# A change to a kernel

A Trainium2 kernel in Tile. Each change is traced through the code before it is run; then its result is given, and at the end why.

## The inputs

From the reference program:

~~~python
D_MODEL = 2048
BATCH = 1
SEQ = 256
DEPTH = 1
CTX_LEN = 256
GRID_W = 64
EPS = 1e-6
N_MOD = 6
CONV_DIM = 2048
CONV_WIDTH = 31
DN_HEADS = 16
DN_DK = 128
DN_DV = 128
DN_QK = DN_HEADS * DN_DK
DN_V = DN_HEADS * DN_DV
SHORT_CONV = 5
CHUNK = 64
PEER_HEADS = 8
PEER_KEYS = 128
PEER_EXPERTS = PEER_KEYS * PEER_KEYS
PEER_QDIM = 256
PEER_HALF = PEER_QDIM // 2
PEER_TOPK = 16
PEER_BLOCK = 128
COL_GLU = 2 * CONV_DIM
COL_QKV = 2 * DN_QK + DN_V
COL_Z = DN_V
COL_AB = 4 * DN_HEADS
COL_BR = 2 * D_MODEL
IN_COLS = COL_GLU + COL_QKV + COL_Z + COL_AB + COL_BR
kernel_name = 'hybrid_conv_gdn_peer_prefix_dit'
_drawn_inputs = setup_inputs
def setup_inputs(seed: int = 0) -> dict:
    key = jax.random.key(seed)
    ks = jax.random.split(key, 28)
    f32 = jnp.float32
    D = D_MODEL
    def nrm(k, shape, scale):
        return jax.random.normal(k, shape, f32) * scale
    dt = jnp.exp(jax.random.uniform(ks[14], (DEPTH, 2, DN_HEADS), f32,
                                    float(np.log(1e-3)), float(np.log(1e-1))))
    return {
        'x': nrm(ks[0], (BATCH, SEQ, D), 1.0),
        'c': nrm(ks[1], (BATCH, D), 1.0),
        'ctx': nrm(ks[2], (BATCH, CTX_LEN, D), 1.0),
        'c_ctx': nrm(ks[3], (D,), 1.0),
        'w_mod': nrm(ks[4], (DEPTH, D, N_MOD * D), 0.5 * D ** -0.5),
        'b_mod': nrm(ks[5], (DEPTH, N_MOD * D), 0.02),
        'norm1_g': 1.0 + nrm(ks[6], (DEPTH, D), 0.05),
        'norm2_g': 1.0 + nrm(ks[7], (DEPTH, D), 0.05),
        'w_in': nrm(ks[8], (DEPTH, D, IN_COLS), D ** -0.5),
        'conv_w': nrm(ks[9], (DEPTH, CONV_WIDTH, CONV_DIM), CONV_WIDTH ** -0.5),
        'conv_b': nrm(ks[10], (DEPTH, CONV_DIM), 0.02),
        'conv_ln_g': 1.0 + nrm(ks[11], (DEPTH, CONV_DIM), 0.05),
        'conv_ln_b': nrm(ks[12], (DEPTH, CONV_DIM), 0.02),
        'w_conv_out': nrm(ks[13], (DEPTH, CONV_DIM, D), CONV_DIM ** -0.5),
        'dn_short_w': nrm(ks[15], (DEPTH, SHORT_CONV, COL_QKV), SHORT_CONV ** -0.5),
        'dn_a_log': jnp.log(jax.random.uniform(ks[16], (DEPTH, 2, DN_HEADS), f32, 1.0, 16.0)),
        'dn_dt_bias': dt + jnp.log(-jnp.expm1(-dt)),
        'dn_norm_g': 1.0 + nrm(ks[17], (DEPTH, DN_DV), 0.05),
        'w_dn_out': nrm(ks[18], (DEPTH, DN_V, D), DN_V ** -0.5),
        'w_out': nrm(ks[19], (DEPTH, D, D), D ** -0.5),
        'peer_w_q': nrm(ks[20], (DEPTH, D, PEER_HEADS * PEER_QDIM), D ** -0.5),
        'peer_key1': nrm(ks[21], (DEPTH, PEER_HEADS, PEER_KEYS, PEER_HALF), PEER_HALF ** -0.5),
        'peer_key2': nrm(ks[22], (DEPTH, PEER_HEADS, PEER_KEYS, PEER_HALF), PEER_HALF ** -0.5),
        'peer_u': nrm(ks[23], (DEPTH, PEER_EXPERTS, D), D ** -0.5),
        'peer_v': nrm(ks[24], (DEPTH, PEER_EXPERTS, D), PEER_HEADS ** -0.5),
        'final_g': 1.0 + nrm(ks[25], (D,), 0.05),
    }
def setup_inputs(seed=0):
    import zlib
    import numpy as np
    out = dict(_drawn_inputs(seed))
    spreads = {}
    factors = {'ctx': 3.62,
     'c_ctx': 5.771,
     'b_mod': 3.448,
     'norm1_g': 4.549,
     'norm2_g': 15.256,
     'conv_b': 37.259,
     'conv_ln_g': 40.247,
     'conv_ln_b': 64.0,
     'dn_norm_g': 7.417}
    for name, (base, spread) in spreads.items():
        noise = np.random.default_rng([zlib.crc32(name.encode()), seed]).standard_normal(out[name].shape)
        drawn = base * np.exp(spread * noise) if base else spread * noise
        out[name] = jnp.asarray(drawn.astype(out[name].dtype))
    for name, factor in factors.items():
        out[name] = (out[name] * factor).astype(out[name].dtype)
    return out
~~~

## The kernel

This version passes the check below. Parts that the changes do not touch are left out, as marked.

~~~python
import heapq
import itertools
from contextlib import ExitStack
import numpy as np
import concourse.bass as bass
import concourse.tile as tile
from concourse import mybir
from concourse._compat import with_exitstack
F32 = mybir.dt.float32
F32R = mybir.dt.float32r
F16 = mybir.dt.float16
I32 = mybir.dt.int32
U32 = mybir.dt.uint32
U16 = mybir.dt.uint16
AF = mybir.ActivationFunctionType
ALU = mybir.AluOpType
AX = mybir.AxisListType
PSUM = bass.MemoryType.PSUM
DRAM = bass.MemoryType.DRAM
P = 128
D = 2048
T = 256
NCH = D // P
H = 16
PH = 8
NK = 128
TOPK = 16
EPS = 1e-6
GRID_W = 64
ROWS = T // GRID_W
CW = 31
GRP = 8
NGRP = NK // GRP
LAG = 6
RAW = 4
LOOK = {"a0": 0, "a1": 1, "a": 2, "b": 3, "b2": 3, "b3": 3, "u": 3, "c": 3}
SPLIT = {"a0": "P", "a1": "VP", "a": "P", "b": "PPPV", "b2": "PV", "b3": "PPPPV", "u": "PVP", "c": "VVVP"}
GLU_A = 8
Z_AT = (1, 4)
GAP = dict(N=1, C0=3, C=3, P0=1, Pv=3, Pk=4, Pq=3, Pn=2, PG=3, PA=3, PD=3, Pat=2, Pkh=2, Pkl=1,
           L0=4, LX=4, LY=4, F0=5, FX=5, FY=5, FZ=2, IT=4, E=4, Z1=5, Z2=5,
           Sv=2, Sr=4, Sn=4, SS=4, So=3, Ss=1, Sf=1, Sa=2, Sg=5, So2=3,
           M=11.5, M0=1.75, MT=3, V=1.75, VS=3, LN=1.5, NW=1, W=7, D=24, RT=4, RC=6, RB=7, H0=32, HP=12, G0=4)
C_ID, C_ONE, C_IO, C_TF, C_TB, C_SF, C_SB, C_BD, C_IC = 0, 128, 256, 384, 512, 640, 768, 896, 1024
C_LC = 1056
C_LF = C_LC + 2 * 5 * 32
C_END = C_LF + 2 * 2 * 128
QTR = 512
M_LAG = 5
MODS = [(v, at, QTR) for at in range(0, 2048, QTR) for v in (1, 0)]
MODS_2 = [(v, at, 1024) for v in (2, 4, 3, 5) for at in (0, 1024)]
Q_BM, Q_N1, Q_N2, Q_CB, Q_LG, Q_LB, Q_FG, Q_GN = 0, 96, 112, 128, 144, 160, 176, 192
Q_SW = 193
Q_C = Q_SW + 48 * 5
Q_AL = Q_C + 32
Q_DT = Q_AL + 32
Q_CW = Q_DT + 32
Q_END = Q_CW + NCH * CW
def constants():
    i = np.arange(P)
    r, c = i[:, None], i[None, :]
# ... lines 62 to 70 left out
    for s in range(7):
        low = ((r >> (s + 1)) == (c >> (s + 1))) & (((r >> s) & 1) == 1) & (((c >> s) & 1) == 0)
        for d, m in enumerate((low, low.T)):
            if s < 5:
                for b in range(4):
                    at = C_LC + (d * 5 + s) * 32
                    f[32 * b:32 * b + 32, at:at + 32] = m[32 * b:32 * b + 32, 32 * b:32 * b + 32]
            else:
                at = C_LF + (d * 2 + s - 5) * P
                f[:, at:at + P] = m
    f[:, C_IO:C_IO + P] = c
    return f
TAGS_A = {
# ... lines 84 to 88 left out
ALIAS_A = {"sq": "De", "ms": "Gs", "rs": "Zf", "acc": "Lg", "abT": "Lg", "g5": "S", "ab": "kts", "al": "vts", "js": "jp", "ht": "at", "row": "De", "ua": "zt", "ut": "zt"}
TAGS_B = {"sm": (1024, 12), "oh": (512, 8), "row": (2048, 1), "slots": (3072, 1), "cw": (2048, 1)}
def tagged(pool, shape, dt, name, tag, tags):
    n = {F32: 4, F32R: 4, F16: 2, U32: 4}[dt]
    for d in shape[1:]:
        n *= d
    assert n <= tags[tag][0], (name, tag, n)
    return pool.tile(shape, dt, name=name, tag=tag, bufs=tags[tag][1])
def chk(t):
    return t.rearrange("p (c t) -> p c t", t=P)
def bc(ap, axis, shape):
    return ap.unsqueeze(axis).to_broadcast(shape)
@with_exitstack
def body(ctx: ExitStack, tc: tile.TileContext, a: dict, out: bass.AP, dbg=None):
    nc = tc.nc
    dbg = dbg or {}
    cst = ctx.enter_context(tc.tile_pool(name="cst", bufs=1))
    strm = ctx.enter_context(tc.tile_pool(name="strm", bufs=2))
    big = ctx.enter_context(tc.tile_pool(name="big", bufs=8))
    dram = ctx.enter_context(tc.tile_pool(name="dram", bufs=1, space=DRAM))
    god = dram.tile([P, H, T], F32, name="god")
    def unit(name, dt=F32, pool=None):
        return (pool or big).tile([P, 8, T], dt, name=name, tag="u8")
    cur = {"phase": "a"}
    raws, parts, made = [], [], [0, 0]
    todo, serial, now = [], itertools.count(), [0]
    def raw_load(src, name="raw"):
        raw = strm.tile([P, 1024], F32, name=name, tag="raw", bufs=RAW)
        if len(src.shape) == 3:
            raw = raw.rearrange("p (j n) -> p j n", j=src.shape[1])
        nc.sync.dma_start(raw, src)
        return raw
    def source(key):
        if key[0] == "peer_v":
            n = key[2]
            return [a["peer_v"][key[1], n // 2][:, 1024 * (n % 2):1024 * (n % 2) + 1024]]
        return [a[key[0]][key[1]][:, 1024 * u:1024 * u + 1024] for u in range(2)]
    nh = dbg.get("heads", H)
    heads = []
    for h in range(nh):
        heads += [64 + h] + ([78 + h] if h >= 2 else []) + [48 + h, 32 + h]
    order = list(heads)
    for n in range(NCH):
        order += [80 + nh - 2 + i for i, at in enumerate(Z_AT) if at == n] + [n, 16 + n]
    order = [("w_in", nt) for nt in order]
    for n in range(NCH):
        order += [("w_in", 112 + n), ("w_dn_out", n)]
    order += [("w_in", 96 + n) for n in range(NCH)]
    order += [(w, n) for w in ("w_conv_out", "w_out", "w_q") for n in range(NCH)]
    together = [[("w_in", 64), ("w_in", 48), ("w_in", 32)],
                [("w_conv_out", n) for n in range(2)], [("w_q", n) for n in range(2)]]
    order += [("peer_u", n) for n in range(LAG * GRP)]
    for g in range(NGRP):
        if 0 < g <= NGRP - LAG:
            order += [("peer_u", (g + LAG - 1) * GRP + n) for n in range(GRP)]
        order += [("peer_v", g, n) for n in range(NCH)]
    if dbg.get("stop") == 1:
        order = [("w_in", nt) for nt in heads + [78 + nh, 0, 1, 2, 3, 4, 79 + nh, 0, 1, 2, 3, 4]]
    srcs = []
    for key in order:
        group = [t for t in together if key in t]
        if not group:
            srcs += [(key, src) for src in source(key)]
        elif key == group[0][0]:
            srcs += [(k, source(k)[u]) for u in range(2) for k in group[0]]
    def load():
        while len(raws) < LOOK[cur["phase"]] and made[0] < len(srcs):
            key, src = srcs[made[0]]
            raws.append((key, raw_load(src)))
            made[0] += 1
    def prep():
        if not raws:
            return
        key, raw = raws.pop(0)
        hi = strm.tile([P, 1024], F32R, name="whi", tag="whi", bufs=3)
        lo = strm.tile([P, 1024], F32R, name="wlo", tag="wlo", bufs=3)
        nc.scalar.copy(hi, raw)
        order = SPLIT[cur["phase"]]
        eng = nc.gpsimd if order[made[1] % len(order)] == "P" else nc.vector
        made[1] += 1
        eng.tensor_tensor(lo, raw, hi.bitcast(F32), ALU.subtract)
        load()
        parts.append((key, hi.rearrange("p (c n) -> p c n", n=P), lo.rearrange("p (c n) -> p c n", n=P)))
    def mm3(ps, wh, wl, ah, al, start, stop):
        nc.tensor.matmul(ps, wh, ah, start=start, stop=False)
        nc.tensor.matmul(ps, wh, al, start=False, stop=False)
        nc.tensor.matmul(ps, wl, ah, start=False, stop=stop)
    def advance(t, g):
        wait = next(g, None)
        if wait is not None:
            heapq.heappush(todo, (t + wait, next(serial), g))
    def start(g):
        advance(now[0], g)
    def step():
        t, _, g = heapq.heappop(todo)
        now[0] = max(now[0], t)
        advance(t, g)
    def drain():
        while todo:
            step()
    def tick():
        now[0] += 1
        while todo and todo[0][0] <= now[0]:
            step()
    def products(keys, acts, sink, first):
        pss = [[cur["psg"].tile([P, T], F32, name="ps_p", tag="g") for _ in acts] for _ in keys]
        halves = 1 if keys[0][0] == "peer_v" else 2
        for u in range(halves):
            ws = [parts.pop(0) for _ in keys]
            assert [w[0] for w in ws] == keys, (ws, keys)
            for c in range(8):
                for ps, (_, wh, wl) in zip(pss, ws):
                    for p_, (ah, al) in zip(ps, acts):
                        mm3(p_, wh[:, c, :], wl[:, c, :], ah[u][:, c, :], al[u][:, c, :],
                            u == 0 and c == 0, u == halves - 1 and c == 7)
                        tick()
            for _ in keys:
                prep()
        for k, ps in enumerate(pss):
            start(sink(first + k, ps))
    def product(key, acts, sink):
        products([key], acts, lambda _, ps: sink(ps), 0)
    def whole(g):
        while True:
            try:
                next(g)
            except StopIteration as e:
                return e.value
    pf = cst.tile([P, Q_CW], F32, name="pf")
    nc.scalar.dma_start(pf, a["params"][:, :Q_CW])
    cc = cst.tile([P, 3, P], F32, name="cc")
    nc.scalar.dma_start(cc, a["consts"][:, C_ID:C_ID + 3 * P].rearrange("p (a b) -> p a b", b=P))
    ident, ones, iota = cc[:, 0, :], cc[:, 1, :], cc[:, 2, :]
    modL = cst.tile([P, 6, NCH], F32, name="modL")
    modC = cst.tile([P, 2, NCH], F32, name="modC")
    def mod_stream(mods, depth):
        seq = [(v, at, w, r) for v, at, w in mods for r in range(0, D, P * 1024 // w)]
        tiles = []
        def following():
            if not seq and cur["phase"] == "a0":
                cur["phase"] = "a"
                load()
            while len(tiles) <= depth and seq:
                v, at, w, r = seq.pop(0)
                src = a["w_mod"][r:r + P * 1024 // w, v * D + at:v * D + at + w]
                tiles.append(raw_load(src.rearrange("(j p) n -> p j n", p=P)))
            return tiles.pop(0)
        return following
    def mod_part(v, at, w, sc, alloc, psum_tile, following, gap):
        n, tall, wide = w // 4, 1024 // w, w // 512
        ps = psum_tile("ps_mod")[:, :n]
        for c in range(0, NCH, tall):
            raw = following()
            for j in range(tall):
                for g in range(4):
                    nc.tensor.matmul(ps[32 * g:32 * g + 32, :], sc[:, c + j, :], raw[:, j, g * n:(g + 1) * n],
                                     start=(c + j == 0), stop=(c + j == NCH - 1), tile_position=(0, 32 * g))
            yield gap
        row = alloc([P, T], tag="row", name="modrow")[:, :n]
        nc.vector.tensor_copy(row, ps)
        yield GAP['MT']
        tr = psum_tile("ps_modt")[:, :n].rearrange("p (j n) -> p j n", j=wide)
        for j in range(wide):
            nc.tensor.transpose(tr[:, j, :], row[:, j * P:(j + 1) * P], ident)
        cols = tr.rearrange("p j (g r) -> p g j r", r=32)
        q, qn = at // P, w // P
        for r, dst in ((0, modL), (1, modC)):
            if r == 0 or v < 2:
                nc.vector.tensor_tensor(dst[:, v, q:q + qn].rearrange("p (g j) -> p g j", j=wide), cols[:, :, :, r],
                                        pf[:, Q_BM + v * NCH + q:Q_BM + v * NCH + q + qn].rearrange(
                                            "p (g j) -> p g j", j=wide), ALU.add)
        yield GAP['MT']
    def newton_steps(x, shape, gap, tag="sm"):
        y, t = cur["work"](shape, tag=tag, name="rsy"), cur["work"](shape, tag=tag, name="rst")
        nc.vector.tensor_scalar(y.bitcast(I32), x.bitcast(I32), -0.5, 1597463007.0, ALU.mult, ALU.add)
        yield gap
        for _ in range(3):
            nc.vector.tensor_tensor(t, y, y, ALU.mult)
            yield gap
            nc.vector.scalar_tensor_tensor(t, t, -0.5, x, ALU.mult, ALU.mult)
            yield gap
            nc.vector.scalar_tensor_tensor(y, t, 1.5, y, ALU.add, ALU.mult)
            yield gap
        return y
    def inverse_rms(acc):
        work, bank = cur["work"], cur["bank"]
        pt = bank("ps_tok")
        for k in range(2):
            nc.tensor.matmul(pt[:, k:k + 1], acc[:, k * P:(k + 1) * P], ones[:, 0:1], start=True, stop=True)
        ms = work([P, 2], tag="ms")
        nc.vector.tensor_scalar(ms, pt[:, 0:2], 1.0 / D, EPS, ALU.mult, ALU.add)
# ... lines 280 to 282 left out
        for k in range(2):
            nc.vector.tensor_scalar(dg[:, k, :], ident, y[:, k:k + 1], None, ALU.mult)
            nc.tensor.matmul(ps[:, k * P:(k + 1) * P], ones, dg[:, k, :], start=True, stop=True)
        return ps
    if True:
        pa = ExitStack()
        wk = pa.enter_context(tc.tile_pool(name="wk", bufs=2))
        psg = pa.enter_context(tc.tile_pool(name="psg", bufs=3, space=PSUM))
        psd = pa.enter_context(tc.tile_pool(name="psd", bufs=5, space=PSUM))
        def work(shape, dt=F32, tag="f2", bufs=None, name=None):
            return tagged(wk, shape, dt, name or tag, ALIAS_A.get(tag, tag), TAGS_A)
        def bank(name, tag="d"):
            return psd.tile([P, 512], F32, name=name, tag=tag, bufs={"d": 2, "s": 1, "p": 1, "m": 1}[tag])
        cur.update(work=work, psg=psg)
        man = tc.manual_schedule()
        man.__enter__()
        swh = pf[:, Q_SW:Q_SW + 240].rearrange("p (a b) -> p a b", b=5)
        nc.vector.tensor_scalar(pf[:, Q_SW:Q_SW + 240], pf[:, Q_SW:Q_SW + 240], 0.5, None, ALU.mult)
        sc = cst.tile([P, NCH, 32], F32, name="sc")
# ... lines 302 to 310 left out
        for c in range(0, NCH, 2):
            for s, nm in enumerate(("ctxT", "xT")):
                tag = "kT" if c < 4 else "vT" if c < 6 else ("kk", "h2")[(c // 2 * 2 + s) % 2]
                t = work([P, 2, T], tag=tag, name=f"x_{s}")
                nc.scalar.dma_start(t, a[nm][:, c:c + 2, :])
                xs[s] += [t[:, 0, :], t[:, 1, :]]
        def mod_bank(name):
            return bank(name, "m")
        following = mod_stream(MODS, 3)
        def mean_squares():
            acc = work([P, 512], tag="acc")
            for c in range(NCH):
                sq = work([P, 2, T], tag="sq")
                for s in range(2):
                    nc.scalar.square(sq[:, s, :], xs[s][c])
                sq = sq.rearrange("p a b -> p (a b)")
                if c == 0:
                    first = sq
                else:
                    nc.vector.tensor_tensor(acc, first if c == 1 else acc, sq, ALU.add)
                yield 1
            ps_ss = bank("ps_ss", "s")
            nc.tensor.matmul(ps_ss, ones, acc, start=True, stop=True)
            ms = work([P, 512], tag="ms")
            nc.vector.tensor_scalar(ms, ps_ss, 1.0 / D, EPS, ALU.mult, ALU.add)
            yield 1
            r = yield from newton_steps(ms, [P, 512], 0, "rs")
            rstd.append(r.rearrange("p (s t) -> p s t", s=2))
        rstd = []
        gs = work([P, 2, NCH], tag="vn", name="gs")
        def scales(q):
            n = QTR // P
            for s, m in enumerate((modC, modL)):
                nc.vector.scalar_tensor_tensor(gs[:, s, n * q:n * q + n], m[:, 1, n * q:n * q + n], 1.0,
                                               pf[:, Q_N1 + n * q:Q_N1 + n * q + n], ALU.add, ALU.mult)
        def split_ab():
            wab = raw_load(a["w_ab"][:, :1024], "wab").rearrange("p (u c n) -> p u c n", u=2, n=64)
            yield
            for u in range(2):
                nc.scalar.copy(abh[u], wab[:, u])
                nc.vector.tensor_tensor(abl[u], wab[:, u], abh[u].bitcast(F32), ALU.subtract)
        abh = [work([P, 8, 64], F32R, tag="ab", name="abh") for _ in range(2)]
        abl = [work([P, 8, 64], F32R, tag="al", name="abl") for _ in range(2)]
        def first_weights():
            yield from split_ab()
            for _ in range(3):
                load()
                yield
                prep()
        cf = unit("cf").rearrange("p a b -> p (a b)")
        nc.scalar.dma_start(cf, a["consts"])
        squares = mean_squares()
        cur["phase"] = "a1"
        weights = first_weights()
        for i, part in enumerate(MODS[:2]):
            for c, _ in enumerate(mod_part(*part, sc, work, mod_bank, following, 0)):
                if c < 7:
                    next(squares, None)
                if c % 4 == 3:
                    next(squares, None)
                if i == 1:
                    next(weights, None)
        for _ in itertools.chain(squares, weights):
            pass
        cur["phase"] = "a0"
        scales(0)
        hh = [[unit(f"hh_{s}{u}", F32R) for u in range(2)] for s in range(2)]
        hl = [[unit(f"hl_{s}{u}", F32R) for u in range(2)] for s in range(2)]
        def normed(c):
            u = c // 8
            ts = [work([P, T], tag="ht") for _ in range(2)]
            for s in range(2):
                nc.vector.tensor_tensor(ts[s], xs[s][c], rstd[0][:, s, :], ALU.mult)
            for s, m in enumerate((modC, modL)):
                nc.vector.tensor_scalar(ts[s], ts[s], gs[:, s, c:c + 1], m[:, 0, c:c + 1], ALU.mult, ALU.add)
                nc.scalar.copy(hh[s][u][:, c % 8, :], ts[s])
            for s in range(2):
                nc.gpsimd.tensor_tensor(hl[s][u][:, c % 8, :], ts[s], hh[s][u][:, c % 8, :].bitcast(F32), ALU.subtract)
        for c in range(QTR // P):
            normed(c)
        csa = pa.enter_context(tc.tile_pool(name="csa", bufs=1))
        ct = csa.tile([P, 2, P], F32, name="ct")
        nc.vector.tensor_copy(ct.rearrange("p a b -> p (a b)"), cf[:, C_TF:C_TF + 2 * P])
        tri = [ct[:, 0, :], ct[:, 1, :]]
        st = csa.tile([P, 2, P], F32R, name="st")
        nc.vector.tensor_copy(st.rearrange("p a b -> p (a b)"), cf[:, C_SF:C_SF + 2 * P])
        c16 = csa.tile([P, 2 * P + 32], F16, name="c16")
        nc.vector.tensor_copy(c16[:, :P], cf[:, :P])
        nc.vector.tensor_copy(c16[:, P:], cf[:, C_BD:C_BD + P + 32])
        id16, bd16, ic16 = c16[:, :P], c16[:, P:2 * P], c16[:, 2 * P:]
        lv = csa.tile([P, C_END - C_LC], U16, name="lv")
        nc.vector.tensor_copy(lv, cf[:, C_LC:C_END])
        diag = csa.tile([P, P], U16, name="diag")
        nc.vector.tensor_copy(diag, cf[:, :P])
        far = csa.tile([P, 2, P], F16, name="far")
# ... lines 406 to 410 left out
        def mods_chain():
            for part in MODS[2:]:
                yield from mod_part(*part, sc, work, mod_bank, following, GAP['M0'])
                mods_done[0] += 1
        start(mods_chain())
        sh = [P, 4, 2, H]
        beta = csa.tile(sh, F32, name="beta")
        ghi = csa.tile(sh, F32R, name="ghi")
        glo = csa.tile(sh, F32R, name="glo")
        egs = csa.tile([P, 3, 2, 4, H], F32, name="egs")
        decayed = []
        def decays():
# ... lines 423 to 445 left out
            nc.vector.tensor_scalar(xb, xa, -1.0, None, ALU.mult)
            nc.vector.tensor_tensor(xb, xa, xb, ALU.min)
            nc.scalar.activation(e1, xb, AF.Exp)
            yield 3
# ... lines 450 to 457 left out
            nc.vector.tensor_tensor(l1, l1, e1, ALU.add)
            nc.vector.tensor_scalar(xa, xa, 0.0, None, ALU.max)
            nc.vector.tensor_tensor(l1, l1, xa, ALU.add)
            yield 2
# ... lines 462 to 468 left out
            for d in range(2):
                for k, m in enumerate((tri[d], st[:, d, :].bitcast(F32), ones)):
                    nc.tensor.matmul(ps_c[:, k, d], m, gg[:, :, d, :], start=True, stop=True)
            nc.scalar.activation(egs, ps_c[:, 0:3], AF.Exp)
            decayed.append(True)
            if "gg" in dbg:
                nc.sync.dma_start(dbg["gg"], gg.rearrange("p a b c -> p (a b c)"))
# ... lines 476 to 479 left out
        for i in range(2):
            pd = csa.tile([P, 2, T + 4], F32, name=f"pad{i}")
# ... lines 482 to 486 left out
        def short_conv(ps, blk, dst):
            n = len(ps)
            i_pad = n_pad[0] % 2
            n_pad[0] += 1
            while busy[i_pad]:
                yield 1
            busy[i_pad] = True
            pd = pads[i_pad]
            dst = dst.rearrange("p (s t) -> p s t", s=n)
# ... lines 496 to 508 left out
            def __init__(x, h):
                x.h, x.kT = h, None
        def in_k(x, ps):
            kT = work([P, 512], tag="kT")
            yield from short_conv(ps, 16 + x.h, kT)
            x.kT = kT
        def in_v(x, ps):
            vT = work([P, 512], tag="vT")
            yield from short_conv(ps, 32 + x.h, vT)
            x.vT = vT
        def in_q(x, ps):
            qT = work([P, T], tag="q")
            yield from short_conv(ps, x.h, qT)
            x.qT = qT
        def in_z(x, ps):
            x.zh = work([P, T], tag="z")
            zt = work([P, T], tag="zt")
            nc.scalar.activation(x.zh, ps[0], AF.Copy, scale=0.5)
            nc.scalar.activation(zt, x.zh, AF.Tanh)
            yield 2
            nc.vector.scalar_tensor_tensor(x.zh, zt, 1.0, x.zh, ALU.add, ALU.mult)
        def prepare(x):
            h, kT = x.h, x.kT
            def log_decays(d):
                lgs = []
                for g_ in (ghi, glo):
                    lg = work(B4, F32R, tag="Lg")
                    nc.gpsimd.tensor_tensor(lg, bc(tri[d], 1, B4), bc(g_[:, :, d, h].bitcast(F32), 2, B4), ALU.mult)
                    lgs.append(lg.rearrange("p a b -> p (a b)"))
                return lgs
# ... lines 539 to 573 left out
            for c in range(4):
                kc = kT[:, c * P:(c + 1) * P]
                nc.tensor.matmul(pg[:, c, :], kc, kc, start=True, stop=True)
            nc.vector.tensor_tensor(x.ng, egs[:, 0, :, :, h], x.nb, ALU.mult)
            nc.vector.tensor_tensor(x.ks, egs[:, 1, :, :, h], rk2, ALU.mult)
# ... lines 579 to 590 left out
            for d in range(2):
# ... lines 592 to 604 left out
                K = work(B4, tag="De")
# ... lines 606 to 613 left out
        def invert(x):
            def expand(t, name):
                o = work(B8, F16, tag="h2", name=name)
                nc.vector.tensor_tensor(o.rearrange("p c (b j) -> p c b j", j=32), bc(t, 2, [P, 8, 4, 32]),
                                        bc(bd16.rearrange("p (b j) -> p b j", j=32), 1, [P, 8, 4, 32]), ALU.mult)
                return o
            def expand_t(t):
                tt = work(C8, F16, tag="c8", name="Tt")
                nc.vector.transpose(tt.rearrange("p c j -> p (c j)"), t.rearrange("p c j -> p (c j)"))
                return expand(tt, "Z")
            def compact(name):
                return bank(name)[:, :T].rearrange("p (c j) -> p c j", j=32)
            def both(v):
                return v.rearrange("p (d c) j -> p d c j", d=2)
# ... lines 628 to 635 left out
            X = work(C8, F16, tag="c8", name="Xc")
            nc.vector.tensor_tensor(X, px, nbb, ALU.mult)
            nc.vector.copy_predicated(both(t), bc(lvc[:, :, 0, :], 2, D4), both(X))
            Z = expand_t(t)
            yield GAP['L0']
            for s in range(1, 5):
# ... lines 642 to 644 left out
                X = work(C8, F16, tag="c8", name="Xc")
# ... lines 646 to 651 left out
                if s < 4:
                    Z = expand_t(t)
                    yield GAP['LY']
            Tf = expand(t, "Tf")
            Z = expand_t(t)
            yield GAP['F0']
            half = [slice(0, 4), slice(4, 8)]
            def product(lhs, rhs, name):
                for d in range(2):
                    p_ = chk(bank(name))
                    for c in range(4):
                        m = 4 * d + c
                        nc.tensor.matmul(p_[:, c, :], lhs[:, m, :], id16 if rhs is None else rhs[:, m, :],
                                         start=True, stop=True)
                    yield half[d], d, p_
            for s in (5, 6):
                X = work(B8, F16, tag="h2", name="X")
# ... lines 669 to 674 left out
                Z = work(B8, F16, tag="h2", name="Z")
# ... lines 676 to 679 left out
            IT = work(B8, F16, tag="h2", name="IT")
            nc.vector.tensor_tensor(IT, bc(id16, 1, B8), Tf, ALU.subtract)
            E = work(B8, F16, tag="h2", name="E")
            yield GAP['IT']
            for d in range(2):
                pe = chk(bank("ps_E"))
                for c in range(4):
                    m = 4 * d + c
                    nc.tensor.matmul(pe[:, c, :], x.kh[:, m, :], Tf[:, m, :], start=True, stop=False)
                    nc.tensor.matmul(pe[:, c, :], x.kl[:, m, :], Tf[:, m, :], start=False, stop=True)
                for c in range(4):
                    m = 4 * d + c
# ... lines 692 to 704 left out
        def scan(x):
            h, kT, qT = x.h, x.kT, x.qT
            def sbank(name):
                return chk(bank(name, "s"))
            oacc = work([P, 2, P], tag="oacc")
            S = [None, None]
            order = ((0, 1, 2, 3), (1, 0, 3, 2))
            def scaled_v(n):
                vb = [work([P, P], tag="vb") for _ in range(2)]
                for d in range(2):
                    c = order[d][n]
                    nc.scalar.activation(vb[d], x.vts[:, c, :], AF.Copy, scale=beta[:, c, d, h:h + 1])
                return vb
            vb = scaled_v(0)
            yield GAP['Sv']
            for n in range(4):
                cs = [order[d][n] for d in range(2)]
                r = vb
                if n > 0:
                    pr = sbank("ps_kS")
                    for d, c in enumerate(cs):
                        nc.tensor.matmul(pr[:, d, :], kT[:, c * P:(c + 1) * P], S[d], start=True, stop=True)
                    r = [work([P, P], tag="r") for _ in range(2)]
                    for d, c in enumerate(cs):
# ... lines 729 to 736 left out
                for d, c in enumerate(cs):
                    nc.tensor.matmul(pn[:, d, :], x.Zf[d][:, c, :], r[d], start=True, stop=True)
                vn = work([P, 2, P], tag="vn")
                nc.scalar.copy(vn, pn[:, 0:2, :])
# ... lines 741 to 743 left out
                if n < 3:
                    pS = sbank("ps_S")
                    S2 = [work([P, P], tag="S") for _ in range(2)]
                    for d, c in enumerate(cs):
                        nc.tensor.matmul(pS[:, d, :], kd[:, d, :], vn[:, d, :], start=True, stop=True)
                    for d, c in enumerate(cs):
                        if n == 0:
                            nc.scalar.copy(S2[d], pS[:, d, :])
                        else:
                            nc.vector.scalar_tensor_tensor(S2[d], S[d], egs[:, 2, d, c, h:h + 1], pS[:, d, :],
                                                           ALU.mult, ALU.add)
                if n == 2:
                    yield GAP['So2']
                if n >= 2:
                    po = sbank("ps_o")
                    for d, c in enumerate(cs):
                        nc.tensor.matmul(po[:, 2 * d, :], qT[:, (c - 2) * P:(c - 1) * P], S[d], start=True, stop=True)
                        nc.tensor.matmul(po[:, 2 * d + 1, :], x.at[d][:, c - 2, :], vn[:, d, :], start=True, stop=True)
                    for d, c in enumerate(cs):
                        oa, eg = oacc[:, c - 2, :], egs[:, 0, d, c, h:h + 1]
                        if n == 2:
                            nc.scalar.copy(oa, po[:, 2 * d + 1, :])
                            nc.vector.scalar_tensor_tensor(oa, po[:, 2 * d, :], eg, oa, ALU.mult, ALU.add)
                        else:
                            nc.vector.scalar_tensor_tensor(oa, po[:, 2 * d, :], eg, oa, ALU.mult, ALU.add)
                            nc.vector.tensor_tensor(oa, po[:, 2 * d + 1, :], oa, ALU.add)
                if n < 3:
                    S = S2
# ... lines 772 to 793 left out
        WPAD = GRID_W + CW - 1
        up, up_done = [None] * NCH, [False] * NCH
        half_a = {}
        def glu_a(n, ps):
            if n % 5 == 0:
                t_ = unit(f"up_{n // 5}").rearrange("p a b -> p (a b)")
                nc.gpsimd.memset(t_, 0.0)
                for j in range(min(5, NCH - n)):
                    up[n + j] = t_[:, j * ROWS * WPAD:(j + 1) * ROWS * WPAD].rearrange("p (r w) -> p r w", r=ROWS)
            half_a[n] = cur["work"]([P, T], tag="ua")
            nc.scalar.activation(half_a[n], ps[0], AF.Copy, scale=0.5)
            yield 1
        def glu_b(n, ps):
            ut = cur["work"]([P, T], tag="ut")
            nc.scalar.activation(ut, ps[0], AF.Tanh, scale=0.5)
            yield 1
            nc.vector.scalar_tensor_tensor(up[n][:, :, 15:15 + GRID_W], ut.rearrange("p (r w) -> p r w", r=ROWS), 1.0,
                                           half_a[n].rearrange("p (r w) -> p r w", r=ROWS), ALU.add, ALU.mult)
            up_done[n] = True
        def glu(n):
            product(("w_in", n), [acts[1]], lambda ps: glu_a(n, ps))
            product(("w_in", 16 + n), [acts[1]], lambda ps: glu_b(n, ps))
# ... lines 816 to 818 left out
        def follow(x, ps):
            yield from in_q(x, ps)
            yield GAP['P0']
            while len(prepared) < x.h or x.kT is None or not decayed:
                yield 1
            if "mark" in dbg:
# ... lines 825 to 833 left out
        def mods_rest():
            following = mod_stream(MODS_2[:nh // 2], 1)
            for part in MODS_2[:nh // 2]:
                yield from mod_part(*part, sc, work, mod_bank, following, GAP['M'])
        first_jobs = [(("w_in", 64), (0, 1)), (("w_in", 48), (0, 1)), (("w_in", 32), (1,))]
        free = [psg.tile([P, T], F32, name="ps_p", tag="g") for _ in range(3)] + [bank("ps_p")[:, :T] for _ in range(2)]
        pss = [[free.pop(0) for _ in seqs] for _, seqs in first_jobs]
        ps_ab = [bank("ps_ab0", "s"), bank("ps_ab1", "p")]
        def first_products(q, which, ab):
            n = QTR // P
            for i in range(n):
                c = n * q + i
                if q and ab and i < n - 2:
                    normed(c + 2)
                u, e = c // 8, c % 8
                if ab:
                    for s in range(2):
                        mm3(ps_ab[s][:64, :T], abh[u][:, e, :], abl[u][:, e, :], hh[s][u][:, e, :], hl[s][u][:, e, :],
                            c == 0, c == NCH - 1)
                        tick()
                for j in which:
                    _, wh, wl = ws[j]
                    for p_, s in zip(pss[j], first_jobs[j][1]):
                        mm3(p_, wh[:, e, :], wl[:, e, :], hh[s][u][:, e, :], hl[s][u][:, e, :], c == 0, c == NCH - 1)
                        tick()
        n_q = D // QTR
        for q in range(n_q):
            while mods_done[0] < 2 * q + 2:
                step()
            if q:
                scales(q)
                for c in range(2):
                    normed(QTR // P * q + c)
            if q == n_q - 1:
                first_products(q - 1, [1, 2], False)
            if q % (n_q // 2) == 0:
                ws = [parts.pop(0) for _ in first_jobs]
                assert [w[0] for w in ws] == [j[0] for j in first_jobs]
            if q < n_q - 1:
                for _ in range(min(M_LAG, len(todo))):
                    step()
                first_products(q, range(3) if q < n_q - 2 else [0], True)
            if q == n_q // 2 - 1:
                cur["phase"] = "a1"
                load()
                for _ in first_jobs:
                    for _ in range(2):
                        if todo:
                            step()
                    prep()
                cur["phase"] = "a0"
        for j, what in enumerate((in_v, in_k, follow)):
            first_products(n_q - 1, [j], j == 0)
            prep()
            start(what(hd[0], pss[j]))
            if j == 0:
                start(decays())
        start(mods_rest())
        for h in range(1, nh):
            x = hd[h]
            product(("w_in", 64 + h), acts, lambda ps: in_v(x, ps))
            if h >= 2:
                z = hd[h - 2]
                product(("w_in", 78 + h), [acts[1]], lambda ps: in_z(z, ps))
            product(("w_in", 48 + h), acts, lambda ps: in_k(x, ps))
            product(("w_in", 32 + h), [acts[1]], lambda ps: follow(x, ps))
        if dbg.get("stop") == 1:
            for h in (nh - 2, nh - 1):
                product(("w_in", 80 + h), [acts[1]], lambda ps: in_z(hd[h], ps))
                for k in range(5):
                    product(("w_in", k), [acts[1]], lambda ps: iter(()))
            drain()
            man.__exit__(None, None, None)
            if "go" in dbg:
                for n in range(nh):
                    nc.sync.dma_start(dbg["go"][:, n], god[:, n, :])
# ... lines 910 to 922 left out
    with ExitStack() as pb:
        cur["phase"] = "b"
        big2 = pb.enter_context(tc.tile_pool(name="big2", bufs=7))
        wk = pb.enter_context(tc.tile_pool(name="wkb", bufs=2))
        psg = pb.enter_context(tc.tile_pool(name="psgb", bufs=3, space=PSUM))
        psd = pb.enter_context(tc.tile_pool(name="psdb", bufs=5, space=PSUM))
        def work(shape, dt=F32, tag="sm", bufs=None, name=None):
            return tagged(wk, shape, dt, name or tag, tag if tag in TAGS_B else "sm", TAGS_B)
        def bank(name, dt=F32):
            return psd.tile([P, 512], dt, name=name, tag="d")
        cur.update(work=work, psg=psg, bank=bank)
        def split(dh, dl, src):
            nc.scalar.copy(dh, src)
            nc.gpsimd.tensor_tensor(dl, src, dh.bitcast(F32), ALU.subtract)
        def add_up(acc, x, eng=nc.gpsimd):
            if acc[0] is None:
                acc[0] = x
            else:
                if acc[1] is None:
                    acc[1] = work([P, T], tag="acc")
                eng.tensor_tensor(acc[1], acc[0], x, ALU.add)
                acc[0] = acc[1]
        def total(acc, name):
            ps = bank(f"ps_{name}")[:, :T]
            nc.tensor.matmul(ps, ones, acc[1], start=True, stop=True)
            return ps
        def at(t, n):
            return t[n // 8][:, n % 8, :]
        gh = [unit(f"gh_{u}", F32R, big2) for u in range(2)]
        gl = [unit(f"gl_{u}", F32R, big2) for u in range(2)]
        def reload():
            tiles = []
            for n in range(NCH + 3):
                if n < NCH:
                    tiles.append(work([P, T], tag="go"))
                    nc.sync.dma_start(tiles[n], god[:, n, :])
                if n >= 3:
                    split(at(gh, n - 3), at(gl, n - 3), tiles[n - 3])
                yield GAP['G0']
        yd = [unit(f"yd_{u}", F32, big2) for u in range(2)]
        cv = [big2.tile([P, 8, T], F32, name=f"cv_{u}", tag="gx", bufs=2) for u in range(2)]
# ... lines 964 to 966 left out
        def gated(gate, ps_y, dst):
            yh = work([P, T], tag="yh")
            nc.scalar.activation(yh, ps_y, AF.Copy, scale=0.5)
            nc.vector.scalar_tensor_tensor(dst, gate, 1.0, yh, ALU.add, ALU.mult)
        conv_done, dn_done = [], []
        def convolution():
            acc = [None, None]
            for n in range(NCH):
                while not up_done[n]:
                    yield 4
                if n % 2 == 0:
# ... lines 978 to 982 left out
                for i in range(1, CW):
                    d_ = cvn[n].rearrange("p (r w) -> p r w", r=ROWS) if i == CW - 1 else pr
                    nc.vector.scalar_tensor_tensor(d_, up[n][:, :, i:i + GRID_W], cw[:, n, i:i + 1], pr, ALU.mult,
                                                   ALU.add)
                    yield GAP['V']
                add_up(acc, cvn[n])
            cur["phase"] = "b2"
            yield 14
            while len(dn_done) < NCH:
                yield 4
            ps_mu = total(acc, "mu")
# ... lines 994 to 1029 left out
        def br_dn(ps):
            gt = work([P, T], tag="gt")
            gates.append(gt)
            nc.scalar.activation(gt, ps[0], AF.Tanh, scale=0.5)
            yield 1
        def dn_out(n, ps):
            gated(gates[n], ps[0], at(yd, n))
            dn_done.append(n)
            yield 1
# ... lines 1039 to 1042 left out
        def br_conv(n, ps):
            nc.scalar.activation(at(gts, n), ps[0], AF.Tanh, scale=0.5)
            yield 1
# ... lines 1046 to 1048 left out
        def conv_out(n, ps):
            mg = work([P, T], tag="mg")
            gated(at(gts, n), ps[0], mg)
            yield 1
            nc.vector.tensor_tensor(mg, mg, at(yd, n), ALU.add)
            split(at(mh, n), at(ml, n), mg)
        if "mark" in dbg:
            print("MARK LN", now[0], len(conv_done))
        while len(conv_done) < 4:
            step()
        if "mark" in dbg:
            print("MARK LN", now[0], len(conv_done))
        mh = [unit(f"mh_{u}", F32R) for u in range(2)]
        ml = [unit(f"ml_{u}", F32R) for u in range(2)]
        products([("w_conv_out", n) for n in range(2)], [(ch, cl)], conv_out, 0)
        x2 = []
        def early_loads():
            yield 10
            for u in range(2):
                x2.append(unit(f"x2_{u}"))
                nc.sync.dma_start(x2[u], a["xT"][:, 8 * u:8 * u + 8, :])
                yield GAP['D']
            x2.append(unit("keys", F32, big2).rearrange("p a b -> p (a b)"))
            nc.sync.dma_start(x2[2], a["keys"])
# ... lines 1073 to 1080 left out
        x2d = dram.tile([P, NCH, T], F32, name="x2d")
        ss2 = [None, None]
        def w_out(n, ps):
            xo = at(x2, n)
            nc.vector.scalar_tensor_tensor(xo, ps[0], modL[:, 2, n:n + 1], xo, ALU.mult, ALU.add)
            yield 1
            sq = work([P, T], tag="sqv")
            nc.scalar.square(sq, xo)
            add_up(ss2, sq, nc.vector)
# ... lines 1090 to 1092 left out
        def save_x2():
            for u in range(2):
                yield GAP['D']
                nc.sync.dma_start(x2d[:, 8 * u:8 * u + 8, :], x2[u])
# ... lines 1097 to 1130 left out
        slots = work([P, 3, T], tag="slots")
        wd = [dram.tile([4, P, 2048], F32, name=f"wd{q}") for q in range(4)]
        pss = [None, None]
        def top16(v, i, src):
            nc.vector.max(v[:, 0:8], src)
            nc.vector.max_index(i[:, 0:8], v[:, 0:8], src)
            nc.vector.match_replace(src, v[:, 0:8], src, -3e38)
            nc.vector.max(v[:, 8:16], src)
            nc.vector.max_index(i[:, 8:16], v[:, 8:16], src)
# ... lines 1140 to 1209 left out
        def one_hots(t):
            oa = work([P, P], tag="oh", name="oa")
            ob = work([P, P], tag="oh", name="ob")
            nc.vector.tensor_scalar(oa, iota, slots[:, 0, t:t + 1], slots[:, 2, t:t + 1], ALU.is_equal, ALU.mult)
            nc.vector.tensor_scalar(ob, iota, slots[:, 1, t:t + 1], None, ALU.is_equal)
            return oa, ob
        def dump(t64, raw):
            for q in range(4):
                nc.sync.dma_start(wd[q][t64], raw[q])
                dumped.append(q)
                if t64 == 3 and q == 0:
                    ready(0)
                yield GAP['D']
# ... lines 1223 to 1240 left out
        def routing():
            while len(chosen) < 4:
                yield 2
            for tt in range(2):
                yield from route(tt)
                for k in range(2):
                    yield from weights(2 * tt + k)
# ... lines 1248 to 1250 left out
        def u_sink(g, j, ps):
            nc.scalar.activation(G[g][:, j, :], ps[0], AF.Gelu_apprx_tanh)
            yield 1
        def u_group(g):
            if g % 6 < 4:
                G[g] = unit(f"G{g}", F32)
            else:
                G[g] = big2.tile([P, 8, T], F32, name=f"G{g}", tag="gx", bufs=2)
            for j in range(GRP):
                product(("peer_u", g * GRP + j), act2, lambda ps: u_sink(g, j, ps))
# ... lines 1261 to 1290 left out
        def v_group(g):
            ph, pl = hp[g]
            for n in range(NCH):
                if n == 4 and g + 1 < NGRP:
                    ready(g + 1)
                product(("peer_v", g, n), [([ph], [pl])], lambda ps: v_sink(g, n, ps))
        x3, ss3 = [], [None, None]
        def reload_x():
            for u in range(2):
                x3.append(unit(f"x3_{u}", F32))
                nc.sync.dma_start(x3[u], x2d[:, 8 * u:8 * u + 8, :])
                yield GAP['D'] / 2
        def ready(g):
            start(hidden(g))
# ... lines 1305 to 1339 left out
def feature_tiles(w):
    n = w.shape[1] // P
    return np.ascontiguousarray(w.reshape(NCH, P, n, P).transpose(2, 1, 0, 3)).reshape(n, P, NCH * P)
def columns(v):
    return np.moveaxis(v.reshape(v.shape[:-1] + (-1, P)), -1, 0).reshape(P, -1)
# ... lines 1345 to 1349 left out
    for at, v in (
        (Q_BM, columns(i["b_mod"][0])), (Q_N1, columns(i["norm1_g"][0])), (Q_N2, columns(i["norm2_g"][0])),
        (Q_CB, columns(i["conv_b"][0])), (Q_LG, columns(i["conv_ln_g"][0])), (Q_LB, columns(i["conv_ln_b"][0])),
        (Q_FG, columns(i["final_g"])), (Q_GN, columns(i["dn_norm_g"][0])),
        (Q_CW, i["conv_w"][0].reshape(CW, NCH, P).transpose(2, 1, 0).reshape(P, -1)),
        (Q_SW, i["dn_short_w"][0].reshape(5, 48, P).transpose(2, 1, 0).reshape(P, -1)),
# ... lines 1356 to 1381 left out
def kernel(**inputs):
# ... lines 1383 to 1386 left out
    for name, arr in layout(inputs).items():
        arrays[f"in_{name}_dram"] = arr
        args[name] = nc.dram_tensor(f"in_{name}_dram", arr.shape, mybir.dt.from_np(arr.dtype),
                                    kind="ExternalInput").ap()
    out = nc.dram_tensor("out_0_dram", (P, NCH, T), F32, kind="ExternalOutput").ap()
# ... lines 1392 to 1397 left out
~~~

## The check

Each version is built for the chip and then run in the instruction-level simulator with its race detector on. The run must end, and the outputs must be finite and agree with the reference within bounds. A version can fail by a data race, a semaphore race, a deadlock, NaN or inf, wrong values, a read of memory that it has not written, or a refusal by the build. The simulator fills memory that was never written with NaN and refuses most reads of bytes that still belong to an earlier tile. Tile gives a tile its slot at its first write; tiles of one tag take their slots in the order in which the code first writes them, while other ready work may be reordered; a deadlock over slots is found when the kernel is built. The race detector takes semaphore waits and drains, with what follows from them, as order. Queue order serves between TensorE's matmuls and transposes, except in the row-tile case below; on another engine it does not order a compute instruction's write after an earlier compute instruction's read, whatever the distance. It also counts as data races, when nothing orders them, two engines on one PSUM bank and 32-partition quadrant, reads included; two matmuls from different row tiles of one tiling mode into one bank and quadrant; and two Pool instructions in which different Q7 cores both read or both write the same 16 partitions, the cores being counted from each operand's start partition. A wait on an engine's compute instruction covers its earlier compute instructions. Most reads of SBUF or PSUM bytes last written under another tensor's name are refused, padding included.

## Change 1, to the kernel above

~~~diff
--- before.py
+++ after.py
@@ -33,8 +33,8 @@
 NGRP = NK // GRP
 LAG = 6
 RAW = 4
-LOOK = {"a0": 0, "a1": 1, "a": 2, "b": 3, "b2": 3, "b3": 3, "u": 3, "c": 3}
-SPLIT = {"a0": "P", "a1": "VP", "a": "P", "b": "PPPV", "b2": "PV", "b3": "PPPPV", "u": "PVP", "c": "VVVP"}
+LOOK = {"a0": 0, "a": 2, "b": 3, "b2": 3, "b3": 3, "u": 3, "c": 3}
+SPLIT = {"a0": "VP", "a": "P", "b": "PPPV", "b2": "PV", "b3": "PPPPV", "u": "PVP", "c": "VVVP"}
 GLU_A = 8
 Z_AT = (1, 4)
 GAP = dict(N=1, C0=3, C=3, P0=1, Pv=3, Pk=4, Pq=3, Pn=2, PG=3, PA=3, PD=3, Pat=2, Pkh=2, Pkl=1,
@@ -151,8 +151,8 @@
             srcs += [(key, src) for src in source(key)]
         elif key == group[0][0]:
             srcs += [(k, source(k)[u]) for u in range(2) for k in group[0]]
-    def load():
-        while len(raws) < LOOK[cur["phase"]] and made[0] < len(srcs):
+    def load(n=0):
+        while len(raws) < max(n, LOOK[cur["phase"]]) and made[0] < len(srcs):
             key, src = srcs[made[0]]
             raws.append((key, raw_load(src)))
             made[0] += 1
@@ -354,13 +354,13 @@
         def first_weights():
             yield from split_ab()
             for _ in range(3):
-                load()
+                load(1)
                 yield
                 prep()
         cf = unit("cf").rearrange("p a b -> p (a b)")
         nc.scalar.dma_start(cf, a["consts"])
         squares = mean_squares()
-        cur["phase"] = "a1"
+        cur["phase"] = "a0"
         weights = first_weights()
         for i, part in enumerate(MODS[:2]):
             for c, _ in enumerate(mod_part(*part, sc, work, mod_bank, following, 0)):
@@ -368,11 +368,10 @@
                     next(squares, None)
                 if c % 4 == 3:
                     next(squares, None)
-                if i == 1:
+                if c % 2:
                     next(weights, None)
         for _ in itertools.chain(squares, weights):
             pass
-        cur["phase"] = "a0"
         scales(0)
         hh = [[unit(f"hh_{s}{u}", F32R) for u in range(2)] for s in range(2)]
         hl = [[unit(f"hl_{s}{u}", F32R) for u in range(2)] for s in range(2)]
@@ -869,19 +868,18 @@
             if q % (n_q // 2) == 0:
                 ws = [parts.pop(0) for _ in first_jobs]
                 assert [w[0] for w in ws] == [j[0] for j in first_jobs]
-            if q < n_q - 1:
-                for _ in range(min(M_LAG, len(todo))):
-                    step()
-                first_products(q, range(3) if q < n_q - 2 else [0], True)
+            if q == n_q - 1:
+                break
+            for _ in range(min(M_LAG, len(todo))):
+                step()
+            for j in range(3 if q < n_q - 2 else 1):
+                first_products(q, [j], j == 0)
+                if q == n_q // 2 - 1:
+                    if j:
+                        prep()
+                    load(1)
             if q == n_q // 2 - 1:
-                cur["phase"] = "a1"
-                load()
-                for _ in first_jobs:
-                    for _ in range(2):
-                        if todo:
-                            step()
-                    prep()
-                cur["phase"] = "a0"
+                prep()
         for j, what in enumerate((in_v, in_k, follow)):
             first_products(n_q - 1, [j], j == 0)
             prep()
~~~

### Trace

1. Hunks in order.
- `LOOK`/`SPLIT`: key "a1" goes; "a0" gets split engines "VP" and keeps look-ahead 0.
- `load(n=0)`: fills `raws` up to `max(n, LOOK)`; tag "raw" (4 slots of [P,1024] F32).
- `first_weights`: `load(1)`; tags "raw", "whi", "wlo".
- Phase is "a0" from the start of the first mods; the later assignment goes.
- `weights` advances at odd `c` of both parts rather than at every `c` of part 1. Tags "ab", "al", "raw", "whi", "wlo" are written earlier.
- Main quarter loop: products run one job `j` at a time, second-half preps sit between jobs, a `break` ends q=3, and six pairs of optional `step()` calls go. PSUM tiles `pss`, `ps_ab` are touched in another order.

2. Does a weight go missing because the look-ahead disappears? Formerly "a1" made each `prep` load one more raw, so one raw was left over after `first_weights`. Now `prep` calls `load()` with n=0 and LOOK["a0"]=0, which loads nothing. In `first_weights`, trip 1 is `load(1)` (made[0]=1), yield, prep (parts=1); trip 2 gives made[0]=2, parts=2; trip 3 gives 3 and 3. `raws` is then empty. At q=0, `ws` pops three parts; the grouping in `srcs` lists u=0 of 64, 48, 32 first, so the assertion holds.

3. Does the generator finish in time? `mod_part` with w=512 has tall=2, so 8 yields plus two 'MT' yields: c=0..9. Odd `c` gives five advances per part. Advance 1 runs `split_ab` to its yield; 2 finishes it and does `load(1)`; 3 and 4 each prep and load; 5 preps and ends. All end within part 0, and the default in `next(weights, None)` covers part 1.

4. Can the earlier raw loads deadlock on four slots? `following` holds 4 mod tiles and pops one, leaving 3 unread. At c=1 tiles m0 and m1 have been read by traced matmuls and m2, m3, m4 are unread, so `wab` takes the fourth slot needing only earlier matmuls. At c=2 the load of m5 waits for the read of m2, whose matmuls follow at once on TensorE and need only m2 and `sc`. At c=3 the advance reads `wab` and then loads the first weight; m4, m5, m6 are unread, so again 3+1=4. At c=5 prep reads weight 0 before weight 1 is loaded. At c=9 the last prep loads nothing. A weight load therefore waits only on earlier-traced readers, and a mod load only on those or on the next matmuls, which need nothing behind that load. No cycle forms.

5. ScalarE and VectorE now meet these splits among the squares of part 0. Could `nc.scalar.copy(abh[u], wab[:, u])` block a square that TensorE needs before it can free a raw slot? The copy waits on the `wab` DMA, whose slot by step 4 needs only matmuls traced earlier. `ps_ss` is not traced until all 16 squares are. The row copy of part 0 on VectorE comes after `abl` and a `lo` subtraction, both of which wait on earlier DMAs. Every edge points backwards, so this closes.

6. Do the moved tiles change the order within a tag? `abh`/`abl` share tags "kts"/"vts"; their neighbours in printed code belong to head processing, later. `sq` and `acc` use other tags and keep their relative order. The left-out lines of `TAGS_A` hide the counts, but the sequence of first writes per tag is the same.

7. Engines: made[1]=0,1,2 select V, P, V; at q=1, made[1]=3,4,5 select P, V, P. Both are SBUF-to-SBUF subtractions over 128 partitions, all starting at partition 0, so Pool cores keep their own partitions. The Trainium skill's GPSIMD page forbids that engine PSUM only, and no PSUM operand appears.

8. Second halves, q=1. After job 0, `load(1)` fetches 64 u=1 (made[0]=4). After job 1, `prep()` makes its part and `load(1)` fetches 48. After job 2, prep makes 48 and `load(1)` fetches 32; the final `prep()` makes 32. Three parts result, in the order asserted at q=2. The 3-slot tag "whi": the first prep takes the slot of `ws[0]`, whose last matmuls were traced in job 0 of q=1; the second takes `ws[1]`, finished in job 1; the third takes `ws[2]`, finished in job 2. Same for "wlo". `ws` is replaced at q=2 before any further use, so no tile is read after its release.

9. Does splitting the jobs read activations before they exist? `normed(c + 2)` runs only with `ab`, that is j=0, for i=0,1; c and c+1 of the quarter are made beforehand. For q=1: 4, 5 before, 6 and 7 within job 0; jobs 1 and 2 then read 4..7, all written. For q=2 `range(1)` gives job 0 with ab, as before. At q=3, 12 and 13 are made, then `first_products(2, [1, 2], False)` reads 8..11, and 14, 15 come in the closing loop's j=0 pass.

10. Does each accumulator still get every contribution once? Job 0 and ab: quarters 0, 1, 2, then 3 in the closing loop. Jobs 1, 2: quarters 0, 1, then 2 at q=3, then 3. `c == 0` starts and `c == NCH - 1` stops each. The five `pss` areas and two `ps_ab` are separate tiles, each padded to a bank; the skill's PSUM page says a first matmul clears bits only in its own bank and quadrants, so interleaving is harmless.

11. Could the closing `prep()` find `raws` empty and return silently, leaving a later `parts.pop(0)` to fail? Phase "a" is set in `following` when `seq` is empty and the phase is "a0". There are 8 parts × 8 tiles = 64; call 61 fetches the last, and call 62 sets "a" and loads two raws. At q=3 `mods_done[0] < 8` forces all parts, hence call 62, before the loop. Three unread mod tiles plus two weights make five for four slots, so the second waits for tile 62, whose matmuls follow immediately. Three closing preps then give three parts, with look-ahead 2 refilling; the next keys are 65, matching `product(("w_in", 64 + h)...)`.

12. Removed steps: the `step()` calls at q=1 only advanced the mods chain early. `while mods_done[0] < 2 * q + 2` still forces parts 6 and 8 before `scales`, and `break` at q=3 skips only code that was disabled there. The initial `mods_done` is in left-out lines; the unchanged conditions need the same value.

13. Weighing: no fault was met. The riskiest new access is the q=1 prep overwriting the "whi" slots between jobs; it closes because `first_products(q, [j], j == 0)` completes the readers of slot j before the prep that takes it. The remaining risk is a use of "a1" in an unseen line. The forecast is a pass with the same arithmetic.

Verdict before the run: it passes the check (chance of passing: 90 in 100).

### Result

The version passed the check.

## Why change 1 passed

A near version deadlocked:

~~~text
DeadlockException: Deadlock detected!
Tile raw_1071 (needed by I-1072, InstDMACopy from kernel.py::119) is waiting for a slot of tag 'raw' (without tag= or offset=, a tile's tag is its name) of pool 'strm' (bufs=4); all of that tag's slots are held by raw_1032, raw_1049, raw_1051, raw_1065.
Tile whi_1061 (needed by I-1063, InstTensorCopy from kernel.py::165) is waiting for a slot of tag 'whi' (without tag= or offset=, a tile's tag is its name) of pool 'strm' (bufs=3); all of that tag's slots are held by whi_1007, whi_1045, whi_936.
If the tiles on a line above must be live at the same time, raise bufs= for their tag or give some of them another tag.
[cut]
~~~

From that version to this one:

~~~diff
--- before.py
+++ after.py
@@ -34,6 +34,6 @@
 LAG = 6
 RAW = 4
-LOOK = {"a0": 0, "a1": 1, "a": 2, "b": 3, "b2": 3, "b3": 3, "u": 3, "c": 3}
-SPLIT = {"a0": "P", "a1": "VP", "a": "P", "b": "PPPV", "b2": "PV", "b3": "PPPPV", "u": "PVP", "c": "VVVP"}
+LOOK = {"a0": 0, "a": 2, "b": 3, "b2": 3, "b3": 3, "u": 3, "c": 3}
+SPLIT = {"a0": "VP", "a": "P", "b": "PPPV", "b2": "PV", "b3": "PPPPV", "u": "PVP", "c": "VVVP"}
 GLU_A = 8
 Z_AT = (1, 4)
@@ -152,6 +152,6 @@
         elif key == group[0][0]:
             srcs += [(k, source(k)[u]) for u in range(2) for k in group[0]]
-    def load():
-        while len(raws) < LOOK[cur["phase"]] and made[0] < len(srcs):
+    def load(n=0):
+        while len(raws) < max(n, LOOK[cur["phase"]]) and made[0] < len(srcs):
             key, src = srcs[made[0]]
             raws.append((key, raw_load(src)))
@@ -355,5 +355,5 @@
             yield from split_ab()
             for _ in range(3):
-                load()
+                load(1)
                 yield
                 prep()
@@ -361,5 +361,5 @@
         nc.scalar.dma_start(cf, a["consts"])
         squares = mean_squares()
-        cur["phase"] = "a1"
+        cur["phase"] = "a0"
         weights = first_weights()
         for i, part in enumerate(MODS[:2]):
@@ -373,5 +373,4 @@
         for _ in itertools.chain(squares, weights):
             pass
-        cur["phase"] = "a0"
         scales(0)
         hh = [[unit(f"hh_{s}{u}", F32R) for u in range(2)] for s in range(2)]
@@ -874,17 +873,11 @@
             for _ in range(min(M_LAG, len(todo))):
                 step()
-            half = q == n_q // 2 - 1
-            if half:
-                cur["phase"] = "a1"
             for j in range(3 if q < n_q - 2 else 1):
                 first_products(q, [j], j == 0)
-                if half:
-                    if raws:
+                if q == n_q // 2 - 1:
+                    if j:
                         prep()
-                    load()
-            if half:
-                step()
-                prep()
-                cur["phase"] = "a0"
+                    load(1)
+            if q == n_q // 2 - 1:
                 prep()
         for j, what in enumerate((in_v, in_k, follow)):
~~~

The easy place to break is the number of preps at the half-way quarter. Three "whi" and three "wlo" slots hold second halves of 64, 48 and 32, and the first of these is read until c=15. So exactly three preps may run there. This version gives three: `first_weights` leaves `raws` empty because LOOK["a0"] is 0, `if j:` skips job 0, and one `prep()` follows job 2. Each overwrites the slot of a job already traced.

The near version ran `first_weights` in phase "a1" with look-ahead 1, so one raw was left over. Then `if raws:` prepped after all three jobs, and `step()`, `prep()`, `prep()` followed: five preps. The fourth `nc.scalar.copy(hi, raw)` is the InstTensorCopy of the message, likely with whi_936, whi_1007 and whi_1045 being the three second halves. Their readers need later `hh` columns, whose `nc.scalar.copy(hh...)` is behind that copy and which need later mods. Those mods need "raw" slots, held partly by unprepped weights; raw_1071 is likely such a mod tile.

The rule is the message's: a tile waits until a slot of its tag is released. Nothing of the near version reached a chip. The old kernel was protected by exactly three preps there.

The trace in hindsight. Step 8 decided it, with step 2 showing `raws` empty and step 11 the refill.

Step 1 is false: "six pairs of optional `step()` calls" are three pairs, six calls. Step 6 is false: "the sequence of first writes per tag is the same" fails for "raw", where `wab` now follows the fifth mod tile instead of the twelfth; step 4 covers that order. Step 7 is false: "forbids that engine PSUM only"; that page also requires a wait when one core reads partitions another core has just written.

Steps 6 and 12 rest partly on left-out lines (`TAGS_A`, initial `mods_done`). The pass settles those doubts, and step 13's about "a1" elsewhere, for the checker; a chip was not run.

To carry over. When weight prefetch is moved between jobs, count the preps, including any leftover raw, against the slots of the split tags and ask which readers must be traced before each slot is free. Look-ahead left by an earlier phase changes that count.
